# A change to a kernel

A Trainium2 kernel in Tile. Each change is traced through the code before it is run; then its result is given, and at the end why.

## The inputs

From the reference program:

~~~python
D_MODEL = 2048
BATCH = 1
SEQ = 256
DEPTH = 1
GRID_W = 64
CTX_LEN = 256
D_MIX = D_MODEL
HG_WIDTH = D_MIX // 2
HG_HEADS = 8
HG_DK = HG_WIDTH // HG_HEADS
HG_DV = HG_WIDTH // HG_HEADS
HG_CHUNK = 64
RG_WIDTH = D_MIX - HG_WIDTH
RG_BLOCKS = 8
RG_BW = RG_WIDTH // RG_BLOCKS
RG_CONV = 4
RG_C = 8.0
FFN_CONV = 3
D_FF = 11 * D_MODEL // 4
N_PROJ = 5 * HG_WIDTH + 2 * RG_WIDTH
EPS = 1e-6
kernel_name = "hybrid_hgrn2_rglru_dit_trunk"
_first_inputs = setup_inputs
_narrow_inputs = setup_inputs
~~~

The reference program's inputs, by name, type and shape:

~~~text
x: float32 [1, 256, 2048]
c: float32 [1, 2048]
ctx: float32 [1, 256, 2048]
c_ctx: float32 [2048]
w_mod: float32 [1, 2048, 12288]
b_mod: float32 [1, 12288]
norm_g: float32 [1, 4, 2048]
w_in: float32 [1, 2048, 7168]
hg_lower_bounds: float32 [1, 2, 1024]
hg_norm_g: float32 [1, 1024]
rg_conv_w: float32 [1, 4, 1024]
rg_conv_b: float32 [1, 1024]
rg_wa: float32 [1, 2, 8, 128, 128]
rg_ba: float32 [1, 2, 1024]
rg_wx: float32 [1, 2, 8, 128, 128]
rg_bx: float32 [1, 2, 1024]
rg_lambda: float32 [1, 2, 1024]
w_out: float32 [1, 2048, 2048]
ffn_w_up: float32 [1, 2048, 11264]
ffn_conv_w: float32 [1, 3, 11264]
ffn_conv_b: float32 [1, 11264]
ffn_w_down: float32 [1, 5632, 2048]
~~~

## The kernel

This version passes the check below.

~~~python
from contextlib import ExitStack
import numpy as np
import concourse.bass as bass
import concourse.tile as tile
from concourse import mybir
from concourse._compat import with_exitstack
F32 = mybir.dt.float32
F32R = mybir.dt.float32r
U8 = mybir.dt.uint8
AF = mybir.ActivationFunctionType
OP = mybir.AluOpType
PSUM = bass.MemoryType.PSUM
D = 2048
KC = D // 128
T = 256
NH = 8
DFF = 11 * D // 4
NJ = DFF // 128
GW = 64
GR = T // GW
EPS = 1e-6
_SM = {}
_off = 0
for _n, _w in (("c", 32), ("g", 64), ("bm", 96), ("lb", 16), ("hg", 8), ("cw", 32), ("cb", 8),
               ("ba", 16), ("bx", 16), ("lam", 16), ("fw", 3 * 2 * NJ), ("fb", 2 * NJ)):
    _SM[_n] = _off
    _off += _w
SMALL = _off
EARLY = [("rx", 0), ("rx", 1), ("rx", 2), ("zf", 0), ("zb", 0), ("v", 0)]
ORDER = [("q", 0), ("zf", 1), ("zb", 1), ("rx", 3), ("v", 1), ("q", 1),
         ("zf", 2), ("zb", 2), ("rg", 0), ("rx", 4), ("v", 2), ("q", 2),
         ("zf", 3), ("zb", 3), ("rg", 1), ("rx", 5), ("v", 3), ("q", 3),
         ("zf", 4), ("zb", 4), ("rg", 2), ("v", 4), ("q", 4),
         ("zf", 5), ("zb", 5), ("rg", 3), ("v", 5), ("q", 5),
         ("zf", 6), ("zb", 6), ("rg", 4), ("rx", 6), ("v", 6), ("q", 6),
         ("zf", 7), ("zb", 7), ("rg", 5), ("v", 7), ("q", 7),
         ("rx", 7), ("g", 0), ("g", 1), ("g", 2), ("rg", 6), ("g", 3), ("g", 4), ("g", 5), ("rg", 7), ("g", 6), ("g", 7)]
BASE = {"q": 0, "zf": 8, "zb": 16, "v": 24, "g": 32, "rx": 40, "rg": 48}
@with_exitstack
def dit_block_kernel(
    ctx: ExitStack,
    tc: tile.TileContext,
    small: bass.AP,
    xs: bass.AP,
    xr: bass.AP,
    rows: bass.AP,
    wmod: bass.AP,
    wearly: bass.AP,
    win: bass.AP,
    wout: bass.AP,
    wup: bass.AP,
    wdn: bass.AP,
    wgate: bass.AP,
    ident_d: bass.AP,
    masks_d: bass.AP,
    sel_d: bass.AP,
    out: bass.AP,
):
    nc = tc.nc
    ctx.enter_context(tc.manual_schedule())
    pe, act, dve, pool = nc.tensor, nc.scalar, nc.vector, nc.gpsimd
    def sub(t, off, dims):
        return bass.AP(tensor=t.tensor, offset=t.offset + off, ap=[list(t.ap[0])] + dims)
    cp = ctx.enter_context(tc.tile_pool(name="cp", bufs=1))
    wp = ctx.enter_context(tc.tile_pool(name="wp", bufs=1))
    mp = ctx.enter_context(tc.tile_pool(name="mp", bufs=2))
    psm = ctx.enter_context(tc.tile_pool(name="psm", bufs=3, space=PSUM))
    psl = ctx.enter_context(tc.tile_pool(name="psl", bufs=2, space=PSUM))
    pss = ctx.enter_context(tc.tile_pool(name="pss", bufs=1, space=PSUM))
    psx = ctx.enter_context(tc.tile_pool(name="psx", bufs=1, space=PSUM))
    def mbank():
        return psm.tile([128, 512], F32, name="mb", tag="mb")
    def lbank():
        return psl.tile([128, 512], F32, name="lv", tag="lv")
    turn = {"s": 0}
    def sbank(which=None):
        if which is None:
            which = turn["s"] = 1 - turn["s"]
        return pss.tile([128, 512], F32, name="sd", tag=f"sd{which}")
    def xbank():
        return psx.tile([128, 512], F32, name="xb", tag="xb")
    sm = cp.tile([128, SMALL], F32, name="sm")
    nc.sync.dma_start(sm, small)
    def P(name, k=0, n=1):
        o = _SM[name] + k
        return sm[:, o:o + n]
    ident = cp.tile([128, 128], F32, name="ident")
    masks = cp.tile([128, 7, 128], U8, name="masks")
    sel = cp.tile([4, 2], F32, name="sel")
    ones = cp.tile([128, 1], F32, name="ones")
    dve.memset(ones, 1.0)
    entries = []
    gens = []
    halves = []
    fetched, ring = {}, {}
    state = {"next": 0, "split": 0, "fetch": 0}
    H = 1024
    LATER = object()
    BACK = ("rg_all", "mod2_all", "mod2_sum", "norms", "mix_gen", "transposes", "gate2", "second_norm", "gate_rows",
            "first_norm")
    RING = 3
    DEPTH = 5
    LEAD = 4
    def add_entry(**e):
        e["half0"] = len(halves)
        e["nh"] = e.get("nh", 2)
        halves.extend((len(entries), h) for h in range(e["nh"]))
        entries.append(e)
    def fetch(upto=None):
        while state["fetch"] < (upto or len(entries)):
            j = state["fetch"]
            if j >= RING:
                e = entries[j - RING]
                if state["next"] <= j - RING if e["nh"] == 0 else state["split"] < e["half0"] + e["nh"]:
                    return
            fetched[j] = wp.tile([128, D], F32, name="wf", tag="wf", bufs=RING)
            n = entries[j]["nh"] * H or D
            nc.sync.dma_start(fetched[j][:, :n], entries[j]["src"])
            state["fetch"] += 1
    def split_to(k, lo=dve):
        while state["split"] <= min(k, len(halves) - 1):
            j, h = halves[state["split"]]
            if j not in fetched:
                return
            wh = wp.tile([128, H], F32R, name="wh", tag="wh", bufs=DEPTH)
            wl = wp.tile([128, H], F32R, name="wl", tag="wl", bufs=DEPTH)
            w = fetched[j][:, h * H:(h + 1) * H]
            if entries[j].get("hi") == "dve":
                dve.tensor_copy(wh, w)
            else:
                act.activation(wh, w, AF.Copy)
            lo.tensor_tensor(wl, w, wh.bitcast(F32), op=OP.subtract)
            ring[state["split"]] = (wh, wl)
            state["split"] += 1
            fetch()
    def step(which=None):
        later = []
        for g in which or list(gens):
            try:
                if next(g) is LATER:
                    later.append(g)
            except StopIteration:
                gens.remove(g)
        for g in later:
            try:
                next(g)
            except StopIteration:
                gens.remove(g)
    def alive(*names):
        return [g for g in gens if g.__name__ in names]
    def drain():
        while gens:
            step()
    def run(upto):
        while state["next"] < upto:
            i = state["next"]
            e = entries[i]
            for name in e.get("after", ()):
                while alive(name):
                    step(alive(name))
            for c in range(e["nt"]):
                split_to(e["half0"] + c * e["nh"] // e["nt"] + LEAD)
                if "pre" in e:
                    e["pre"](c)
                step()
                e["mm"](c, (lambda h: ring[e["half0"] + h]) if e["nh"] else fetched[i])
            if e.get("done"):
                e["done"]()
            state["next"] += 1
            fetch()
    def run_group(n):
        i = state["next"]
        ps = [entries[i + b]["view"]() for b in range(n)]
        for kc in range(KC):
            for b in range(n):
                k = entries[i + b]["half0"]
                entries[i + b]["mmk"](ps[b], kc, lambda h: ring[k + h], kc)
        for b in range(n):
            entries[i + b]["done"]()
        state["next"] += n
    def tasks_after(gen):
        gens.insert(sum(g.__name__ not in BACK for g in gens), gen)
    def add_s1(src, h, n, after, view=None, hi="act", order=range(KC)):
        box = {}
        nt = n // 128
        per = KC // nt
        def start():
            box["ps"] = mbank()[:, :n] if view is None else view()
            return box["ps"]
        def mmk(ps, kc, get, i):
            wh, wl = get(kc // 8)
            w = slice(kc % 8 * 128, (kc % 8 + 1) * 128)
            hh, hl = h["hh"][:, kc, :n], h["hl"][:, kc, :n]
            pe.matmul(ps, wh[:, w], hh, start=(i == 0), stop=False)
            pe.matmul(ps, wh[:, w], hl, start=False, stop=False)
            pe.matmul(ps, wl[:, w], hh, start=False, stop=(i == KC - 1))
        def mm(c, get):
            if c == 0:
                start()
            for i in range(c * per, (c + 1) * per):
                mmk(box["ps"], order[i], get, i)
        def done():
            g = after(box["ps"])
            if g is not None:
                tasks_after(g)
        add_entry(src=src, nt=nt, mm=mm, mmk=mmk, view=start, done=done, hi=hi)
    pre = ExitStack()
    hp = tc.tile_pool(name="hp", bufs=1, side="right")
    hpool = hp.__enter__()
    h1 = {"hh": hpool.tile([128, KC, 512], F32R, name="hh"), "hl": hpool.tile([128, KC, 512], F32R, name="hl")}
    lp_ = tc.tile_pool(name="oyp", bufs=1)
    oyp = lp_.__enter__()
    oy = oyp.tile([128, KC, T], F32, name="oy")
    ot, yt = oy[:, :NH, :], oy[:, NH:, :]
    tp = pre.enter_context(tc.tile_pool(name="tp", bufs=1))
    xt = [oy.rearrange("p (k a) t -> p k (a t)", a=2), tp.tile([128, KC // 2, 512], F32, name="xt")]
    def xk(kc, n=1):
        h, k = divmod(kc, KC // 2)
        return xt[h][:, k:k + n, :] if n > 1 else xt[h][:, k, :]
    mod1 = {}
    def add_mod1(g, q, after, whole):
        rows = 2 if whole else 4
        def mm(c, get):
            if q == 0:
                mod1["ps"] = sbank(g // 4)
            ps = mod1["ps"][0:rows, :]
            for k in range(4):
                if whole:
                    pe.matmul(ps, cs[:, :, 4 * q + k], get[:, k * 512:(k + 1) * 512],
                              start=(q == 0 and k == 0), stop=(q == 3 and k == 3))
                    continue
                wh, wl = get(k // 2)
                cc = c4[:, 4 * q + k, :]
                s = slice(k % 2 * 512, (k % 2 + 1) * 512)
                pe.matmul(ps, cc, wh[:, s], start=(q == 0 and k == 0), stop=False)
                pe.matmul(ps, cc, wl[:, s], start=False, stop=(q == 3 and k == 3))
        def done():
            if q == 3:
                tasks_after(after(mod1["ps"], sel if rows == 4 else ident[0:2, 0:2]))
        add_entry(src=wmod[g, q], nt=1, nh=0 if whole else 2, mm=mm, done=done)
    s1 = cp.tile([128, 2, KC], F32, name="s1")
    sh1 = cp.tile([128, 2, KC], F32, name="sh1")
    def mod1_sums(ps, sel):
        n = sel.shape[0]
        sb = tp.tile([4, 512], F32, name="msb", tag="msb", bufs=2)[0:n, :]
        act.activation(sb, ps[0:n, :], AF.Copy)
        yield
        yield
        for j in range(4):
            pe.matmul(ps[:, 2 * j:2 * j + 2], sb[:, j * 128:(j + 1) * 128], sel, start=True, stop=True)
        yield
        return ps[:, 0:8].rearrange("p (j w) -> p w j", w=2)
    def mod1_shift(g):
        def gen(ps, sel):
            v = yield from mod1_sums(ps, sel)
            b = P("bm", 4 * g, 4)[:, None, :].to_broadcast([128, 2, 4])
            dve.tensor_tensor(sh1[:, :, 4 * g:4 * g + 4], v, b, op=OP.add)
        return gen
    def mod1_scale(g):
        def h1_gen(ps, sel):
            v = yield from mod1_sums(ps, sel)
            b = P("bm", 16 + 4 * g, 4)[:, None, :].to_broadcast([128, 2, 4])
            g0 = P("g", 4 * g, 4)[:, None, :].to_broadcast([128, 2, 4])
            d = s1[:, :, 4 * g:4 * g + 4]
            dve.tensor_tensor(d, v, b, op=OP.add)
            dve.scalar_tensor_tensor(d, d, 1.0, g0, op0=OP.add, op1=OP.mult)
            yield
            while not xdone:
                yield
            for kc in range(4 * g, 4 * g + 4):
                f = tp.tile([128, 512], F32, name="hf", tag="hf", bufs=2)
                for w in range(2):
                    t = slice(w * 256, (w + 1) * 256)
                    act.activation(h1["hh"][:, kc, t], xk(kc)[:, t], AF.Identity,
                                   bias=sh1[:, w, kc:kc + 1], scale=s1[:, w, kc:kc + 1])
                    (pool if 0 < g < 3 else dve).tensor_scalar(
                        f[:, t], xk(kc)[:, t], s1[:, w, kc:kc + 1], sh1[:, w, kc:kc + 1], op0=OP.mult, op1=OP.add)
                dve.tensor_tensor(h1["hl"][:, kc, :], f, h1["hh"][:, kc, :].bitcast(F32), op=OP.subtract)
                if kc % 2:
                    yield
        return h1_gen
    early = {}
    rgsrc, raws = {}, {}
    def add_early(g, third):
        def mm(c, get):
            wh, wl = get(0)
            b = 2 * third + c
            if g == 0:
                early[b] = (mbank, mbank, mbank, lbank, lbank, xbank)[b]()
            for k in range(4):
                kc = 4 * g + k
                w = slice(c * 512 + k * 128, c * 512 + (k + 1) * 128)
                pe.matmul(early[b], wh[:, w], h1["hh"][:, kc, :], start=(kc == 0), stop=False)
                pe.matmul(early[b], wh[:, w], h1["hl"][:, kc, :], start=False, stop=False)
                pe.matmul(early[b], wl[:, w], h1["hh"][:, kc, :], start=False, stop=(kc == KC - 1))
        def done():
            if g == 3:
                for b in range(2 * third, 2 * third + 2):
                    name, i = EARLY[b]
                    tasks_after(rx_raw(i, early[b]) if name == "rx" else raw(name, early[b]))
        add_entry(src=wearly[g, third], nt=2, nh=1, mm=mm, done=done, after=("h1_gen",))
    due = iter((14, 16, 18, 22, 24, 26, 29, 31, 32, 32, 32, 32))
    todo = [(g, third) for g in range(4) for third in range(3)]
    n = next(due)
    for i in range(32):
        g, q = divmod(i, 4)
        g, kind = divmod(g, 2)
        add_mod1(4 * kind + g, q, (mod1_shift, mod1_scale)[kind](g), i < 12)
        while todo and n == i + 1:
            add_early(*todo.pop(0))
            n = next(due, None)
    n_start = len(entries)
    afters = {
        "rx": lambda b, ps: rx_raw(b, ps), "rg": lambda b, ps: rgate_gen(b, ps), "zf": lambda h, ps: z_gen(h, 0, ps),
        "zb": lambda h, ps: z_gen(h, 1, ps), "v": lambda h, ps: v_gen(h, ps), "q": lambda h, ps: q_gen(h, ps),
        "g": lambda h, ps: g_gen(h, ps)}
    for i, (name, b) in enumerate(ORDER):
        add_s1(win[i], h1, 512 if name in ("rx", "zf", "zb", "v") else 256,
               lambda ps, name=name, b=b: afters[name](b, ps), hi="dve" if name == "rg" else "act")
    n_close = len(entries) - 2
    n_g = len(entries)
    mix = {}
    last = [0, 1, 2, 3, 4, 5, 8, 9, 10, 11, 12, 13, 14, 15, 6, 7]
    for n in range(KC):
        add_s1(wout[n], mix, 256, lambda ps, n=n: out_gen(n, ps), order=last if n == 0 else range(KC))
    n_out = len(entries)
    h2 = {}
    upbox = {}
    def up_view(j, half):
        def f():
            upbox[j, half] = (mbank, lbank)[half]()[:, :T + 2]
            return upbox[j, half]
        return f
    for j in range(NJ):
        add_s1(wup[j], h2, T + 2, lambda ps: None, view=up_view(j, 0))
        add_s1(wup[NJ + j], h2, T + 2, lambda ps, j=j: up_gen(j), view=up_view(j, 1))
    n_up = len(entries)
    dn = {}
    def down_mm(half, kc, tb, wh, wl):
        ah, al = dn[half * NJ + kc]
        t = slice(tb * 128, (tb + 1) * 128)
        for a, w, first, last in ((ah, wh, True, False), (ah, wl, False, False), (al, wh, False, True)):
            for n in range(2):
                s = slice(n * 512, (n + 1) * 512)
                pe.matmul(dn["ps" + str(half)][tb * 2 + n], a[:, t], w[:, s],
                          start=(kc == 0 and first), stop=(kc == NJ - 1 and last))
    def add_down(half, u):
        def mm(c, get):
            kc = 2 * u + c
            if u == 0 and c == 0:
                dn["ps" + str(half)] = [lbank(), lbank(), sbank(), sbank()] if half == 0 else \
                    [xbank(), mbank(), mbank(), mbank()]
            last = u >= NJ // 2 - 2 and half == 1
            if not last:
                for tb in range(2):
                    down_mm(half, kc, tb, *get(c))
                dn.pop(half * NJ + kc)
            elif u == NJ // 2 - 2:
                dn["w", c] = get(c)
            else:
                for k in range(4):
                    down_mm(half, NJ - 4 + k, c, *(dn["w", k] if k < 2 else get(k - 2)))
                tasks_after(down_gen(1, [2 * c, 2 * c + 1]))
        def pre(c):
            k = half * NJ + 2 * u + c + 2
            if k < 2 * NJ:
                act_split(k)
        def done():
            if u == NJ // 2 - 1:
                if half == 0:
                    tasks_after(down_gen(0, range(4)))
        add_entry(src=wdn[half, u], nt=2, mm=mm, done=done, pre=pre)
    for half in range(2):
        for u in range(NJ // 2):
            add_down(half, u)
    nc.sync.dma_start(sel, sel_d)
    fetch()
    def load_x(q):
        nc.sync.dma_start(xk(4 * q, 4), xs[:, 4 * q:4 * q + 4, :])
    load_x(0)
    nc.sync.dma_start(ident, ident_d)
    mf32 = tp.tile([128, 7 * 128], F32, name="mf32")
    cs = cp.tile([128, 2, KC], F32, name="cs")
    c4 = cp.tile([128, KC, 4], F32R, name="c4")
    sg = tp.tile([128, 32], F32, name="csg")
    act.activation(sg, P("c", 0, 32), AF.Sigmoid)
    dve.tensor_tensor(cs.rearrange("p w k -> p (w k)"), sg, P("c", 0, 32), op=OP.mult)
    cv = cs.rearrange("p w k -> p k w")
    c4v = c4.rearrange("p k (w s) -> p k w s", s=2)
    act.activation(c4v[:, :, :, 0], cv, AF.Copy)
    dve.tensor_tensor(c4v[:, :, :, 1], cv, c4v[:, :, :, 0].bitcast(F32), op=OP.subtract)
    lb = cp.tile([128, 2 * NH], F32, name="lb")
    oml = cp.tile([128, 2 * NH], F32, name="oml")
    sp4, sp8 = P("c", 0, 16), P("c", 16, 16)
    def gate_consts():
        ss_ = tp.tile([128, 16], F32, name="lbs")
        se = tp.tile([128, 16], F32, name="lbe")
        sr = tp.tile([128, 16], F32, name="lbr")
        la = tp.tile([128, 16], F32, name="la")
        lu = tp.tile([128, 16], F32, name="lu")
        lz = tp.tile([128, 16], F32, name="lz")
        lp = tp.tile([128, 16], F32, name="lp")
        lam = P("lam", 0, 16)
        act.activation(la, lam, AF.Abs)
        act.activation(lu, la, AF.Sigmoid, scale=-1.0)
        dve.tensor_tensor(ss_, P("lb", 0, 16), P("lb", 0, 16), op=OP.subtract)
        yield
        act.activation(se, ss_, AF.Exp)
        dve.tensor_scalar(lz, lu, -1.0, 2.0, op0=OP.mult, op1=OP.add)
        dve.reciprocal(lz, lz)
        dve.tensor_tensor(lz, lz, lu, op=OP.mult)
        dve.tensor_tensor(lu, lz, lz, op=OP.mult)
        yield
        dve.reciprocal(sr, se)
        dve.tensor_tensor(se, se, sr, op=OP.mult)
        dve.tensor_tensor(lb, se, se, op=OP.subtract)
        dve.tensor_scalar(oml, lb, -1.0, 1.0, op0=OP.mult, op1=OP.add)
        yield
        dve.tensor_scalar(lp, lu, 2.0 / 17, 2.0 / 15, op0=OP.mult, op1=OP.add)
        for m in (13, 11, 9, 7, 5, 3, 1):
            dve.tensor_tensor(lp, lp, lu, op=OP.mult)
            dve.tensor_scalar(lp, lp, 2.0 / m, None, op0=OP.add)
            if m % 4 == 1:
                yield
        dve.tensor_tensor(lp, lp, lz, op=OP.mult)
        dve.tensor_scalar(la, lam, -1.0, 0.0, op0=OP.mult, op1=OP.max)
        dve.tensor_tensor(lp, lp, la, op=OP.add)
        dve.tensor_scalar(sp4, lp, 4.0, None, op0=OP.mult)
        dve.tensor_scalar(sp8, lp, -8.0, None, op0=OP.mult)
    dummy = cp.tile([128, 1], F32, name="dummy")
    def sqrt_table():
        act.activation(dummy, ones, AF.Sqrt)
    def rsqrt(dst, src, scale, t1, t2):
        dve.tensor_scalar(t1, src, scale, EPS, op0=OP.mult, op1=OP.add)
        act.activation(t2, t1, AF.Sqrt)
        dve.reciprocal(dst, t2)
        dve.tensor_tensor(t2, dst, dst, op=OP.mult)
        dve.scalar_tensor_tensor(t2, t2, -0.5, t1, op0=OP.mult, op1=OP.mult)
        dve.scalar_tensor_tensor(dst, t2, 1.5, dst, op0=OP.add, op1=OP.mult)
    rq = cp.tile([128, 3, 16], F32, name="rq")
    def token_sums(sqs, nb, bank=sbank):
        ps = bank()
        for b in range(nb):
            for i, sq in enumerate(sqs):
                pe.matmul(ps[:, b:b + 1], sq[:, b * 128:(b + 1) * 128], ones,
                          start=(i == 0), stop=(i == len(sqs) - 1))
        return ps[:, :nb]
    def spread(cols, nb, bank=sbank):
        ps = bank()
        for b in range(nb):
            pe.matmul(ps[:, b * 128:(b + 1) * 128], cols[:, b:b + 1].to_broadcast([128, 128]), ident,
                      start=True, stop=True)
        return ps[:, :nb * 128]
    xdone = []
    def first_norm():
        qs = tp.tile([128, 2, 512], F32, name="qs0")
        for q in range(4):
            if q < 3:
                load_x(q + 1)
            for i in range(4 * q, 4 * q + 4, 2):
                sq = tp.tile([128, 2, 512], F32, name="sq", tag="sq", bufs=2)
                act.activation(sq, xk(i, 2), AF.Square)
                if i:
                    dve.tensor_tensor(qs, qs, sq, op=OP.add)
                else:
                    dve.tensor_copy(qs, sq)
            yield
        dve.tensor_tensor(qs[:, 0, :], qs[:, 0, :], qs[:, 1, :], op=OP.add)
        nc.sync.dma_start(mf32, masks_d)
        yield
        yield
        sums = token_sums([qs[:, 0, :]], 4, lbank)
        yield
        c = rq[:, :, 0:4]
        rsqrt(c[:, 0, :], sums, 1.0 / D, c[:, 1, :], c[:, 2, :])
        yield
        pb = spread(c[:, 0, :], 4, lbank)
        yield
        rb0 = tp.tile([128, 512], F32, name="rb0")
        act.activation(rb0, pb, AF.Copy)
        for kc in range(KC):
            pool.tensor_tensor(xk(kc), xk(kc), rb0, op=OP.mult)
        xdone.append(1)
        yield from gate_consts()
    gens.append(first_norm())
    oyf = oy.rearrange("p k t -> p (k t)")
    def raw(name, ps):
        o = {"zf": 0, "zb": 512, "v": 1024}[name]
        act.activation(oyf[:, o:o + 512], ps, AF.Copy)
        raws[name] = oyf[:, o:o + 512]
        return
        yield
    fdone = set()
    def rx_raw(b, ps):
        if b < 7:
            o = {0: 8, 1: 6, 2: 14, 3: 12, 4: 6, 5: 14, 6: 6}[b] * T
            t = oyf[:, o:o + 512]
        else:
            while NH - 1 not in fdone:
                yield
            t = hq.tile([128, 2, 512], F32, name="f", tag="f", bufs=1)[:, 0, :]
        act.activation(raster(t[:, :T]), colmaj(ps[:, :T]), AF.Copy)
        act.activation(t[:, T:], ps[:, T:], AF.Copy)
        rgsrc[b] = t
    def raster(t):
        return t.rearrange("p (r w) -> p w r", r=GR)
    def colmaj(t):
        return t.rearrange("p (w r) -> p w r", r=GR)
    run(n_start)
    while alive("gen", "h1_gen", "raw", "rx_raw"):
        step()
    pool.tensor_copy(masks.rearrange("p l t -> p (l t)"), mf32)
    pre.close()
    gg1 = cp.tile([128, KC], F32, name="gg1")
    s2 = cp.tile([128, KC], F32, name="s2")
    sh2 = cp.tile([128, KC], F32, name="sh2")
    mod2 = {}
    def mod2_fetch(u):
        g, kc = divmod(u, KC)
        if 8 + g < 24 and u not in mod2:
            mod2[u] = mp.tile([128, 512], F32, name="wm", tag="wm", bufs=5)
            nc.sync.dma_start(mod2[u], wmod[8 + g, kc // 4][:, (kc % 4) * 512:(kc % 4 + 1) * 512])
    def mod2_acc(g, acc):
        for kc in range(KC):
            u = KC * g + kc
            for ahead in range(5):
                mod2_fetch(u + ahead)
            w = mod2.pop(u)
            cc = cs[:, 0, kc:kc + 1]
            if kc == 0:
                dve.tensor_scalar(acc, w, cc, None, op0=OP.mult)
            else:
                dve.scalar_tensor_tensor(acc, w, cc, acc, op0=OP.mult, op1=OP.add)
            yield
    def mod2_gen():
        for g in range(12):
            acc = mp.tile([128, 512], F32, name="macc", tag="macc", bufs=2)
            yield from mod2_acc(g, acc)
            gens.append(mod2_sum(g, acc))
    def mod2_sum(g, acc):
        yield
        yield
        yield
        ps = xbank()
        for j in range(4):
            pe.matmul(ps[:, j:j + 1], acc[:, j * 128:(j + 1) * 128], ones, start=True, stop=True)
        v = rq[:, g % 2, 8:12]
        act.activation(v, ps[:, 0:4], AF.Copy)
        yield
        kind, k0 = divmod(g, 4)
        k0 *= 4
        d = (gg1, sh2, s2)[kind][:, k0:k0 + 4]
        dve.tensor_tensor(d, v, P("bm", 32 + 4 * g, 4), op=OP.add)
        if kind == 0:
            dve.tensor_tensor(d, d, P("g", 16 + k0, 4), op=OP.mult)
        if kind == 2:
            dve.scalar_tensor_tensor(d, d, 1.0, P("g", 32 + k0, 4), op0=OP.add, op1=OP.mult)
    def mod2_all():
        g = mod2_gen()
        due = 0.0
        while True:
            i = state["next"]
            due += 1.2 if i < n_g - NH else 0.4 if i < n_g else 1.0
            while due >= 1:
                due -= 1
                try:
                    next(g)
                except StopIteration:
                    return
            yield
    ssq = cp.tile([128, 2 * NH], F32, name="ssq")
    hp2_cm = tc.tile_pool(name="hp2", bufs=1, side="right")
    hq = hp2_cm.__enter__()
    pc = hq.tile([128, 2, T], F32, name="pc")
    pool.memset(pc, 1.0)
    wgs = {}
    def wg_fetch(b):
        if b < NH:
            wgs[b] = hq.tile([128, 4, 128], F32, name="wg", tag="wg")
            nc.sync.dma_start(wgs[b], wgate[b])
    ydone = set()
    def rg_all():
        for b in range(NH):
            while b not in rgsrc:
                yield
            yield from rg_chain(b, rgsrc[b].rearrange("p (a t) -> p a t", a=2))
            ydone.add(b)
            wg_fetch(b + 1)
    def rg_chain(b, x):
        xc = hq.tile([128, 2, T], F32, name="xc", tag="xc")
        dve.tensor_scalar(xc, x, P("cw", 16 + b), P("cb", b), op0=OP.mult, op1=OP.add)
        for j, o, i in ((0, slice(2, T), slice(0, T - 2)), (1, slice(1, T), slice(0, T - 1)),
                        (3, slice(0, T - 1), slice(1, T))):
            dve.scalar_tensor_tensor(xc[:, :, o], x[:, :, i], P("cw", 8 * j + b), xc[:, :, o], op0=OP.mult, op1=OP.add)
            if j == 0:
                yield
        yield
        yield
        xf = xc.rearrange("p a t -> p (a t)")
        for d in range(2):
            k = 8 * d + b
            r, iv, th, t = (hq.tile([128, 512], F32, name=n, tag=n) for n in ("r", "iv", "th", "t"))
            for w, dst, bn in ((0, r, "ba"), (1, iv, "bx")):
                pg = sbank()
                pe.matmul(pg, wgs[b][:, 2 * d + w, :], xf, start=True, stop=True)
                act.activation(dst, pg, AF.Sigmoid, bias=P(bn, k))
            yield
            act.activation(th, r, AF.Tanh, scale=sp4[:, k:k + 1])
            act.activation(r, r, AF.Exp, scale=sp8[:, k:k + 1])
            pool.tensor_tensor(iv, iv, xf, op=OP.mult)
            yield
            pool.tensor_scalar(r, r, 0.5, 0.5, op0=OP.mult, op1=OP.add)
            yield
            dve.scalar_tensor_tensor(t, th, 1.0, r, op0=OP.add, op1=OP.mult)
            dve.scalar_tensor_tensor(r, t, 2.0, r, op0=OP.subtract, op1=OP.mult)
            dve.tensor_scalar(t, r, -2.0, -1.0, op0=OP.mult, op1=OP.add)
            yield
            act.activation(th, th, AF.Sqrt)
            pool.tensor_tensor(r, r, iv, op=OP.mult)
            yield
            dve.scalar_tensor_tensor(th, th, -2.0, r, op0=OP.mult, op1=OP.mult)
            if d == 0:
                dve.tensor_tensor_scan(r[:, T:], t[:, T:], th[:, T:], 0.0, op0=OP.mult, op1=OP.add)
                dve.tensor_tensor_scan(yt[:, b, :], t[:, :T], th[:, :T], r[:, 511:512], op0=OP.mult, op1=OP.add)
            else:
                dve.tensor_tensor_scan(r[:, ::-1], t[:, ::-1], th[:, ::-1], 0.0, op0=OP.mult, op1=OP.add)
            yield
        pool.tensor_tensor(yt[:, b, :], yt[:, b, :], r[:, :T], op=OP.add)
    def rgate_gen(b, ps):
        while b not in ydone:
            yield
        gl = cp.tile([128, T], F32, name="gl", tag="gl", bufs=1)
        act.activation(raster(gl), colmaj(ps), AF.Gelu_apprx_tanh)
        yield
        pool.tensor_tensor(yt[:, b, :], yt[:, b, :], gl, op=OP.mult)
    wg_fetch(0)
    gens.append(rg_all())
    gens.append(mod2_all())
    hd = {}
    def z_gen(h, d, ps):
        if d == 0:
            hd[h] = {"f": hq.tile([128, 2, 512], F32, name="f", tag="f", bufs=1) if h else
                     oyf[:, :1024].rearrange("p (a t) -> p a t", a=2),
                     "k": hq.tile([128, 2, 512], F32, name="k", tag="k", bufs=2)}
        f, k = hd[h]["f"], hd[h]["k"]
        act.activation(k[:, d, :], ps, AF.Sigmoid, scale=-1.0)
        act.activation(f[:, d, :], ps, AF.Sigmoid)
        yield
        o, l = oml[:, 8 * d + h:8 * d + h + 1], lb[:, 8 * d + h:8 * d + h + 1]
        dve.tensor_scalar(f[:, d, :], f[:, d, :], o, l, op0=OP.mult, op1=OP.add)
        dve.tensor_scalar(k[:, d, :], k[:, d, :], o, None, op0=OP.mult)
    def v_gen(h, ps):
        if h:
            vt = hq.tile([128, 512], F32, name="vt", tag="vt")
            act.activation(vt, ps, AF.Copy)
            yield
        else:
            vt = ps
        pt = xbank()
        for j in range(4):
            pe.transpose(pt[:, j * 128:(j + 1) * 128], vt[:, j * 128:(j + 1) * 128], ident)
        v = hq.tile([128, 4, 128], F32, name="v", tag="v", bufs=2)
        act.activation(v.rearrange("p a b -> p (a b)"), pt, AF.Copy)
        hd[h]["v"] = v
    gens.append(z_gen(0, 0, raws["zf"]))
    gens.append(z_gen(0, 1, raws["zb"]))
    gens.append(v_gen(0, raws["v"]))
    def q_gen(h, ps):
        while h and h - 1 in hd:
            yield
        q = hq.tile([128, T], F32, name="q", tag="q")
        act.activation(q, ps, AF.Silu)
        yield from tree(h, q)
    def tree(h, q):
        f, k, v = hd[h]["f"], hd[h]["k"], hd[h]["v"]
        qa = hq.tile([128, 2, T], F32, name="qa", tag="qa")
        ks = hq.tile([128, T], F32, name="ks", tag="kc", bufs=3)
        ad = hq.tile([128, 2, 128], F32, name="ad", tag="ad")
        dve.tensor_tensor(ks, k[:, 0, :T], k[:, 1, :T], op=OP.add)
        dve.tensor_tensor(qa, f[:, :, :T], q[:, None, :].to_broadcast([128, 2, T]), op=OP.mult)
        dve.tensor_tensor_scan(pc[:, 0, T - 2::-1], f[:, 0, 511:T:-1], ones.to_broadcast([128, T - 1]), 1.0,
                               op0=OP.mult, op1=OP.mult)
        dve.tensor_tensor_scan(pc[:, 1, 1:], f[:, 1, T:511], ones.to_broadcast([128, T - 1]), 1.0, op0=OP.mult, op1=OP.mult)
        pool.tensor_tensor(k[:, :, T:], k[:, :, T:], pc, op=OP.mult)
        yield
        yield
        bank = lbank()
        for b in range(2):
            s = slice(b * 128, (b + 1) * 128)
            pe.matmul(bank[:, s], ks[:, s], q[:, s], start=True, stop=True)
        tt, ts = f, 512
        kc, qc = {}, {}
        def join(i):
            dve.copy_predicated(ad, masks[:, i:i + 1, :].to_broadcast([128, 2, 128]), levs.pop(i))
        levs = {}
        for i in range(10):
            hh = 1 << i
            n = T // (2 * hh)
            if 1 < i < 9:
                if i % 2:
                    bank = lbank()
                o = (i + 1) % 2 * T
                for b in range(2):
                    s = slice(b * 128, (b + 1) * 128)
                    pe.matmul(bank[:, o + b * 128:o + (b + 1) * 128], kc[i - 2][:, s], qc[i - 2][:, s],
                              start=True, stop=True)
                levs[i - 2] = bank[:, o:o + T].rearrange("p (a b) -> p a b", a=2)
                if i == 2:
                    first = bank[:, 0:T]
            if i == 3:
                act.activation(ad.rearrange("p a b -> p (a b)"), first, AF.Copy)
            elif i % 2 and i > 3:
                join(i - 4)
                join(i - 3)
            if i < 7:
                kv = sub(k, 0, [[2 * hh, n], [512 + hh, 2], [1, hh]])
                qv = sub(qa, hh, [[2 * hh, n], [T - hh, 2], [1, hh]])
                kc[i] = hq.tile([128, T], F32, name="kc", tag="kc", bufs=3)
                qc[i] = hq.tile([128, T], F32, name="qc", tag="qc", bufs=3)
                for dst, src in ((kc[i], kv), (qc[i], sub(qa, T, [[2 * hh, n], [hh - T, 2], [1, hh]]))):
                    act.activation(dst.rearrange("p (n a i) -> p n a i", a=2, i=hh), src, AF.Copy)
                yield LATER
                if i == 3:
                    join(0)
                pool.tensor_tensor(kv, kv, sub(tt, 1, [[2, n], [ts - 1, 2], [0, hh]]), op=OP.mult)
                dve.tensor_tensor(qv, qv, sub(tt, 0, [[2, n], [ts + 1, 2], [0, hh]]), op=OP.mult)
                tn = hq.tile([128, 2, n], F32, name=f"tn{i}", tag=f"tn{i % 2}")
                dve.tensor_tensor(tn, sub(tt, 0, [[ts, 2], [2, n]]), sub(tt, 1, [[ts, 2], [2, n]]), op=OP.mult)
                tt, ts = tn, n
                fdone.add(h)
            if i == 9:
                lev2 = lbank()
                pe.matmul(lev2[:, 0:128], k[:, 0, 0:128], qa[:, 0, 128:T], start=True, stop=True)
                pe.matmul(lev2[:, 128:T], k[:, 1, 128:T], qa[:, 1, 0:128], start=True, stop=True)
            yield
        ax = q.rearrange("p (a b) -> p a b", a=2)
        act.activation(ax.rearrange("p a b -> p (a b)"), lev2[:, :T], AF.Copy)
        qv = sub(qa, 128, [[T - 128, 2], [1, 128]])
        dve.tensor_tensor(qv, qv, sub(tt, 0, [[ts + 1, 2], [0, 128]]), op=OP.mult)
        yield
        pcx = lbank()
        for s in range(2):
            for d in range(2):
                pe.matmul(pcx[:, s * T:(s + 1) * T], k[:, d, T + s * 128:T + (s + 1) * 128], qa[:, d, :],
                          start=(d == 0), stop=(d == 1))
        ac = qa
        act.activation(ac.rearrange("p a b -> p (a b)"), pcx, AF.Copy)
        yield
        po = lbank()[:, :T]
        for b in range(2):
            t = slice(b * 128, (b + 1) * 128)
            for i, (vi, m) in enumerate(((2, ac[:, 0, t]), (3, ac[:, 1, t]), (b, ad[:, b, :]), (1 - b, ax[:, 1 - b, :]))):
                pe.matmul(po[:, t], v[:, vi, :], m, start=(i == 0), stop=(i == 3))
        act.activation(ot[:, h, :], po, AF.Copy)
        sq = qa[:, 0, :]
        act.activation(sq, po, AF.Square)
        yield
        pq = lbank()
        for b in range(2):
            pe.matmul(pq[:, b:b + 1], sq[:, b * 128:(b + 1) * 128], ones, start=True, stop=True)
        dve.tensor_copy(ssq[:, 2 * h:2 * h + 2], pq[:, 0:2])
        del hd[h]
        hdone.add(h)
    def head_norm(h0, n):
        s = slice(2 * h0, 2 * (h0 + n))
        rsqrt(rso[:, s], ssq[:, s], 1.0 / 128, rq[:, 0, s], rq[:, 1, s])
    rso = cp.tile([128, 2 * NH], F32, name="rso")
    def g_gen(h, ps):
        sg = cp.tile([128, T], F32, name="gl", tag="gl", bufs=1)
        act.activation(sg, ps, AF.Silu)
        while h not in normed:
            yield
        dve.scalar_tensor_tensor(ot[:, h, :], ot[:, h, :], P("hg", h), sg, op0=OP.mult, op1=OP.mult)
        pb = spread(rso[:, 2 * h:2 * h + 2], 2)
        dve.tensor_tensor(ot[:, h, :], ot[:, h, :], pb, op=OP.mult)
    normed, hdone = set(), set()
    def norms():
        while NH - 2 not in hdone:
            yield
        yield
        head_norm(0, NH - 1)
        normed.update(range(NH - 1))
        while NH - 1 not in hdone:
            yield
        yield
        head_norm(NH - 1, 1)
        normed.add(NH - 1)
    gens.append(norms())
    run(n_close)
    while alive("q_gen", "norms", "rg_all", "rgate_gen", "rx_raw"):
        step()
    hp2_cm.__exit__(None, None, None)
    mix_cm = tc.tile_pool(name="mixp", bufs=1)
    mixp = mix_cm.__enter__()
    mix["hh"] = mixp.tile([128, KC, T], F32R, name="mh")
    mix["hl"] = mixp.tile([128, KC, T], F32R, name="ml")
    def mix_split(k):
        a, b = (raster, colmaj) if k < NH else ((lambda x: x), (lambda x: x))
        hi, lo, v = a(mix["hh"][:, k, :]), a(mix["hl"][:, k, :]), b(oy[:, k, :])
        act.activation(hi, v, AF.Copy)
        (pool if k % 3 == 1 else dve).tensor_tensor(lo, v, hi.bitcast(F32), op=OP.subtract)
    def mix_gen():
        for k in (0, 1, 2, 3, 4, 5, 8, 9, 10, 11, 12, 13, 14, 15):
            mix_split(k)
            if k % 4 == 3:
                yield
    gens.append(mix_gen())
    run(n_g)
    while alive("g_gen", "mix_gen"):
        step()
    mix_split(6)
    mix_split(7)
    hp.__exit__(None, None, None)
    def transposes():
        for tb in range(2):
            for q in range(4):
                pt = sbank()
                for j in range(4):
                    pe.transpose(pt[:, j * 128:(j + 1) * 128], x1[:, 4 * q + j, tb * 128:(tb + 1) * 128], ident)
                act.activation(x1t[:, tb, q * 512:(q + 1) * 512], pt, AF.Copy)
                yield
    def act_split(k):
        kc = k % NJ
        ah, al = (ap_.tile([128, T], F32R, name=n, tag=n, bufs=4) for n in ("ah", "al"))
        act.activation(ah, actt[:, kc, :], AF.Copy)
        dve.tensor_tensor(al, actt[:, kc, :], ah.bitcast(F32), op=OP.subtract)
        dn[k] = (ah, al)
    def up_gen(j):
        while not normed2:
            yield
        t = upp.tile([128, 2, T], F32, name="ut", tag="ut", bufs=2)
        u = mp.tile([128, 512], F32, name="macc", tag="macc", bufs=2).rearrange("p (w t) -> p w t", w=2)
        b = upp.tile([128, 2, 2], F32, name="ub", tag="ub", bufs=2)
        for w in range(2):
            ch = w * NJ + j
            p = upbox.pop((j, w))
            dve.tensor_tensor(u[:, w, :], p[:, :T], rb2, op=OP.mult)
            dve.tensor_scalar(b[:, w, 0:1], p[:, T:T + 1], -1.0, None, op0=OP.mult)
            dve.scalar_tensor_tensor(b[:, w, 1:2], b[:, w, 0:1], fws[:, ch:ch + 1], P("fb", ch), op0=OP.mult, op1=OP.add)
            act.activation(t[:, w, :], u[:, w, :], AF.Identity, bias=b[:, w, 1:2], scale=P("fw", 2 * NJ + ch))
        yield
        for w in range(2):
            ch = w * NJ + j
            dve.scalar_tensor_tensor(t[:, w, 1:], u[:, w, :T - 1], P("fw", ch), t[:, w, 1:], op0=OP.mult, op1=OP.add)
            dve.scalar_tensor_tensor(t[:, w, :T - 1], u[:, w, 1:], P("fw", 4 * NJ + ch), t[:, w, :T - 1],
                                     op0=OP.mult, op1=OP.add)
            e = t[:, w, 0::T - 1]
            w02 = sub(sm, _SM["fw"] + ch, [[4 * NJ, 2]])
            dve.scalar_tensor_tensor(e, w02, b[:, w, 0:1], e, op0=OP.mult, op1=OP.add)
        yield
        act.activation(t[:, 0, :], t[:, 0, :], AF.Gelu_apprx_tanh)
        pool.tensor_tensor(actt[:, j, :], t[:, 0, :], t[:, 1, :], op=OP.mult)
    xq = ctx.enter_context(tc.tile_pool(name="xq", bufs=1, side="right"))
    h2_cm = tc.tile_pool(name="h2p", bufs=1, side="right")
    h2p = h2_cm.__enter__()
    x1 = xq.tile([128, KC, T], F32, name="x1")
    nc.sync.dma_start(x1, xr)
    op_cm = tc.tile_pool(name="op", bufs=1, side="right")
    opp = op_cm.__enter__()
    mg = oy
    sacc = opp.tile([128, T], F32, name="sacc")
    sqs = {}
    def out_gen(n, ps):
        sqs[n] = opp.tile([128, T], F32, name="sqm", tag="sqm", bufs=2) if n else sacc
        act.activation(sqs[n], ps, AF.Square)
        if 0 < n < KC - 1:
            pool.tensor_tensor(sacc, sacc, sqs[n], op=OP.add)
        if n == KC - 1:
            sqrt_table()
        act.activation(mg[:, n, :], ps, AF.Identity, scale=gg1[:, n:n + 1])
        return
        yield
    run(n_out)
    fws = masks.rearrange("p l t -> p (l t)").bitcast(F32)[:, :2 * NJ]
    pool.tensor_tensor(fws, P("fw", 0, 2 * NJ), P("fw", 2 * NJ, 2 * NJ), op=OP.add)
    pool.tensor_tensor(fws, fws, P("fw", 4 * NJ, 2 * NJ), op=OP.add)
    pool.tensor_scalar(fws, fws, -1.0, None, op0=OP.mult)
    h2["hh"] = h2p.tile([128, KC, T + 2], F32R, name="h2h")
    h2["hl"] = h2p.tile([128, KC, T + 2], F32R, name="h2l")
    drain()
    rb = opp.tile([128, T], F32, name="rb2")
    c = rq[:, :, 0:2]
    rsqrt(c[:, 0, :], token_sums([sacc, sqs[KC - 1]], 2), 1.0 / D, c[:, 1, :], c[:, 2, :])
    pb = spread(c[:, 0, :], 2)
    v = sh2[:, :, None].to_broadcast([128, KC, 2])
    act.activation(h2["hh"][:, :, T:], v, AF.Copy)
    split_to(entries[n_out + 2]["half0"], lo=pool)
    act.activation(rb, pb, AF.Copy)
    def residual(eng, ks):
        s = slice(ks[0], ks[-1] + 1)
        eng.tensor_tensor(mg[:, s, :], mg[:, s, :], rb[:, None, :].to_broadcast([128, len(ks), T]), op=OP.mult)
        eng.tensor_tensor(x1[:, s, :], x1[:, s, :], mg[:, s, :], op=OP.add)
    def scaled(ks):
        for n in ks:
            act.activation(h2["hh"][:, n, :T], x1[:, n, :], AF.Identity, scale=s2[:, n:n + 1])
            dve.scalar_tensor_tensor(h2["hl"][:, n, :T], x1[:, n, :], s2[:, n:n + 1],
                                     h2["hh"][:, n, :T].bitcast(F32), op0=OP.mult, op1=OP.subtract)
    residual(dve, range(0, 1))
    residual(pool, range(11, 16))
    residual(dve, range(1, 3))
    dve.tensor_tensor(h2["hl"][:, :, T:], v, h2["hh"][:, :, T:].bitcast(F32), op=OP.subtract)
    scaled(range(0, 1))
    residual(dve, range(3, 7))
    scaled(range(1, 3))
    residual(dve, range(7, 11))
    scaled(range(3, 16))
    for ks in (range(0, 4), range(4, 8), range(8, 12), range(12, 16)):
        s = slice(ks[0], ks[-1] + 1)
        act.activation(mg[:, s, :], x1[:, s, :], AF.Square)
        if ks[0]:
            pool.tensor_tensor(mg[:, 0:4, :], mg[:, 0:4, :], mg[:, s, :], op=OP.add)
    qs = mp.tile([128, 512], F32, name="macc", tag="macc", bufs=2)
    pool.tensor_tensor(qs, mg[:, 0:2, :].rearrange("p k t -> p (k t)"), mg[:, 2:4, :].rearrange("p k t -> p (k t)"),
                       op=OP.add)
    normed2 = []
    def second_norm():
        yield
        yield
        c = rq[:, :, 2:4]
        rsqrt(c[:, 0, :], token_sums([qs[:, :T], qs[:, T:]], 2), 1.0 / D, c[:, 1, :], c[:, 2, :])
        yield
        act.activation(rb2, spread(c[:, 0, :], 2), AF.Copy)
        normed2.append(1)
    gens.append(second_norm())
    run_group(2)
    rb2 = cp.tile([128, T], F32, name="gl", tag="gl", bufs=1)
    op_cm.__exit__(None, None, None)
    mix_cm.__exit__(None, None, None)
    lp_.__exit__(None, None, None)
    ap_ = ctx.enter_context(tc.tile_pool(name="ap", bufs=1, reuse_waits="tile"))
    x1t = ap_.tile([128, 2, D], F32, name="x1t")
    actt = ap_.tile([128, NJ, T], F32, name="actt")
    x1f = x1.rearrange("p k t -> p (k t)")
    gacc = x1f[:, :D]
    up_cm = tc.tile_pool(name="upp", bufs=1, reuse_waits="tile")
    upp = up_cm.__enter__()
    gens.append(transposes())
    run(n_out + 12)
    def gate2():
        due = 0.0
        for g in range(4):
            for _ in mod2_acc(12 + g, gacc[:, g * 512:(g + 1) * 512]):
                due += 2.0
                while due >= 1:
                    due -= 1
                    yield
    gens.append(gate2())
    run(n_up - 2)
    act_split(0)
    act_split(1)
    run(n_up)
    drain()
    up_cm.__exit__(None, None, None)
    h2_cm.__exit__(None, None, None)
    dp = ctx.enter_context(tc.tile_pool(name="dp", bufs=1, reuse_waits="tile"))
    gt = dp.tile([128, D], F32, name="gt")
    yg = dp.tile([128, 2, D], F32, name="yg")
    gr = yg[:, 1, :]
    st, f2, f1 = rso[:, 0:8], rso[:, 8:12].rearrange("p (t n) -> p t n", t=2), rso[:, 12:14]
    def gate_rows():
        nc.sync.dma_start(gt, rows[0:1, :].to_broadcast([128, D]))
        nc.sync.dma_start(gr, rows[1:2, :].to_broadcast([128, D]))
        yield
        for n in range(4):
            s = slice(n * 512, (n + 1) * 512)
            ps = mbank()
            pe.matmul(ps, ones.to_broadcast([128, 128]), gacc[:, s], start=True, stop=True)
            dve.tensor_tensor(gt[:, s], ps, gt[:, s], op=OP.add)
            dve.tensor_tensor(gt[:, s], gt[:, s], gr[:, s], op=OP.mult)
            yield
    def down_gen(half, which):
        for i in which:
            ps = dn["ps" + str(half)][i]
            tb, n = divmod(i, 2)
            s = slice(half * 1024 + n * 512, half * 1024 + (n + 1) * 512)
            k = tb * 4 + half * 2 + n
            dve.tensor_tensor(yg[:, tb, s], ps, gt[:, s], op=OP.mult)
            if half == 0:
                yield
            sq = dp.tile([128, 512], F32, name="sqd", tag="sqd", bufs=2)
            act.activation(sq, ps, AF.Square, accum_out=st[:, k:k + 1])
        if half == 1:
            final(which[0] // 2)
    def final(tb):
        dve.tensor_tensor(f2[:, tb, :], st[:, 4 * tb:4 * tb + 2], st[:, 4 * tb + 2:4 * tb + 4], op=OP.add)
        dve.tensor_tensor(f1[:, tb:tb + 1], f2[:, tb, 0:1], f2[:, tb, 1:2], op=OP.add)
        k = slice(4 + tb, 5 + tb)
        rsqrt(rq[:, 0, k], f1[:, tb:tb + 1], 1.0 / D, rq[:, 1, k], rq[:, 2, k])
        for n in (3, 0, 1, 2):
            s = slice(n * 512, (n + 1) * 512)
            if n == 3:
                act.activation(yg[:, tb, s], yg[:, tb, s], AF.Identity, scale=rq[:, 0, k])
                pool.tensor_tensor(yg[:, tb, s], yg[:, tb, s], x1t[:, tb, s], op=OP.add)
            else:
                dve.scalar_tensor_tensor(yg[:, tb, s], yg[:, tb, s], rq[:, 0, k], x1t[:, tb, s],
                                         op0=OP.mult, op1=OP.add)
        for n in (0, 1, 2, 3):
            s = slice(n * 512, (n + 1) * 512)
            (nc.sync, act)[n % 2].dma_start(out[tb * 128:(tb + 1) * 128, s], yg[:, tb, s])
    sqrt_table()
    gens.append(gate_rows())
    run(len(entries))
    drain()
def _cols(a):
    a = np.asarray(a)
    return a.reshape(-1, 128).T
def _blocks(w):
    k, n = w.shape
    return w.reshape(k // 128, 128, n // 128, 128).transpose(2, 1, 0, 3).reshape(n // 128, 128, k)
def _layout(i):
    x = i["x"][0]
    cm = x.reshape(GR, GW, D).transpose(1, 0, 2).reshape(T, D)
    tok = np.concatenate([cm, i["ctx"][0]], axis=0)
    chan = lambda a: a.reshape(a.shape[0], KC, 128).transpose(2, 1, 0)
    small = np.concatenate([
        _cols(i["c"]), _cols(i["c_ctx"]), _cols(i["norm_g"]), _cols(i["b_mod"]), _cols(i["hg_lower_bounds"]),
        _cols(i["hg_norm_g"]), _cols(i["rg_conv_w"]), _cols(i["rg_conv_b"]), _cols(i["rg_ba"]),
        _cols(i["rg_bx"]), _cols(i["rg_lambda"]), _cols(i["ffn_conv_w"]), _cols(i["ffn_conv_b"])], axis=1)
    wmod = i["w_mod"][0].reshape(4, 4, 128, 24, 512).transpose(3, 0, 2, 1, 4).reshape(24, 4, 128, 2048)
    wdn = i["ffn_w_down"][0].reshape(NJ // 2, 2, 128, 2, 1024).transpose(3, 0, 2, 1, 4).reshape(2, NJ // 2, 128, 2048)
    wg = np.stack([i["rg_wa"][0], i["rg_wx"][0]], axis=1)
    wgate = wg.transpose(2, 3, 0, 1, 4).reshape(NH, 128, 4, 128)
    t = np.arange(128)
    xor = t[:, None] ^ t[None, :]
    masks = np.stack([(xor >= (1 << k)) & (xor < (2 << k)) for k in range(7)], axis=1)
    masks = masks.astype(np.float32).reshape(128, 7 * 128)
    win = _blocks(i["w_in"][0])
    we = np.stack([win[BASE[n] + b] for n, b in EARLY]).reshape(3, 2, 128, 4, 512)
    wearly = we.transpose(3, 0, 2, 1, 4).reshape(4, 3, 128, 1024)
    win = win[[BASE[n] + b for n, b in ORDER]]
    sel = np.array([[1, 0], [1, 0], [0, 1], [0, 1]], np.float32)
    rows = np.concatenate([i["b_mod"][:, 5 * D:], i["norm_g"][:, 3]], axis=0)
    return dict(
        small=small, xs=chan(tok), xr=chan(x), rows=rows, wmod=wmod, wearly=wearly, win=win,
        wout=_blocks(i["w_out"][0]), wup=_blocks(i["ffn_w_up"][0]), wdn=wdn, wgate=wgate,
        ident=np.eye(128, dtype=np.float32), masks=masks, sel=sel)
_INS = ["small", "xs", "xr", "rows", "wmod", "wearly", "win", "wout", "wup", "wdn", "wgate", "ident", "masks", "sel"]
def kernel(**inputs):
    import concourse.bacc as _bacc
    import concourse.tile as _tile
    from concourse import mybir as _mybir
    from concourse.bass_utils import run_bass_kernel_spmd as _run
    laid = _layout({k: np.asarray(v) for k, v in inputs.items()})
    nc = _bacc.Bacc("TRN2", target_bir_lowering=False, num_devices=1)
    arrays, args = {}, []
    for name in _INS:
        a = np.ascontiguousarray(laid[name])
        arrays[f"in_{name}_dram"] = a
        args.append(nc.dram_tensor(f"in_{name}_dram", a.shape, _mybir.dt.from_np(a.dtype), kind="ExternalInput").ap())
    args.append(nc.dram_tensor("out_0_dram", (T, D), _mybir.dt.float32, kind="ExternalOutput").ap())
    with _tile.TileContext(nc) as tc:
        dit_block_kernel(tc, *args)
    r = _run(nc, [arrays], core_ids=[0])
    return r.results[0]["out_0_dram"].reshape(1, T, D)
~~~

## The check

Each version is built for the chip and then run in the instruction-level simulator with its race detector on. The run must end, and the outputs must be finite and agree with the reference within bounds. A version can fail by a data race, a semaphore race, a deadlock, NaN or inf, wrong values, a read of memory that it has not written, or a refusal by the build. The simulator fills memory that was never written with NaN and refuses most reads of bytes that still belong to an earlier tile. Tile gives a tile its slot at its first write; tiles of one tag take their slots in the order in which the code first writes them, while other ready work may be reordered; a deadlock over slots is found when the kernel is built.

## Change 1, to the kernel above

~~~diff
--- before.py
+++ after.py
@@ -99,8 +99,8 @@
     BACK = ("rg_all", "mod2_all", "mod2_sum", "norms", "mix_gen", "transposes", "gate2", "second_norm", "gate_rows",
             "first_norm")
     RING = 3
-    DEPTH = 5
-    LEAD = 4
+    DEPTH = 4
+    LEAD = 2
     def add_entry(**e):
         e["half0"] = len(halves)
         e["nh"] = e.get("nh", 2)
~~~

### Trace

1. The single hunk changes two constants.
- `DEPTH = 4` sets `bufs` of tags `wh` and `wl`: [128, 1024] F32R tiles, one pair per weight half, now in four slots each.
- `LEAD = 2` sets how far `run` calls `split_to` ahead of the half being multiplied. `RING = 3` (tag `wf`) is unchanged. SBUF use falls by 2 × 4 KiB per partition, so space is no concern.

2. Ordinary entries in `run`: is every half split before its read, and is a slot reused only after its last reader is issued? `split_to(e["half0"] + c * e["nh"] // e["nt"] + LEAD)` precedes the multiply.
- For nt=2, nh=2, trip c=0 splits through half0+2 and c=1 through half0+3. `mm` reads half0 on the first trip and half0+1 on the second.
- For nt=4, the offsets c*2//4 are 0, 0, 1, 1, so the split end is +2, +2, +3, +3.
- Half0+4 would reuse half0's slot. It is first requested by the next entry at c=0, whose half0 is two larger, after this entry's matmuls were issued.

Closed by that `split_to` index.

3. Entries with other shapes. In `add_mod1`, nt=1 and nh=2, so c=0 splits through half0+2 and reads half0 and half0+1. In `add_early`, nh=1 and the offset c//2 is 0, so half0 is present. With nh=0, `fetched[i]` is used and no half is read. Nothing goes missing with the shorter lead.

4. The first `wout` entry has `order=last`: 0–5, 8–15, 6, 7. Trip c=0 reads kc 0–5, 8, 9, so halves 0 and 1. Trip c=1 ends with kc 6 and 7, in half 0. At c=1 the split has reached half0+3: four live halves, four slots. It fits exactly, and half0+4 comes only with the next entry.

5. The down tail keeps `dn["w", c] = get(c)` from the last but one entry and reads it in the last. Those are the final four halves, and `min(k, len(halves) - 1)` stops further splits. Four slots hold them, so this also closes.

6. `run_group(2)` contains no `split_to`; it relies on an earlier explicit one. Let K = `entries[n_out]["half0"]`. The group reads K and K+1 for entry n_out, K+2 and K+3 for n_out+1, with kc 0–7 using K and K+2 and kc 8–15 using K+1 and K+3. The explicit call is `split_to(entries[n_out + 2]["half0"], lo=pool)`, and that index is K+4.

7. Does that call really reach K+4? The last trip of `run(n_out)` is entry n_out-1, c=1: half0 is K-2, so the split ends at K-2+1+2 = K+1. The explicit call must then split K+2, K+3 and K+4. The stop is `if j not in fetched: return`, with K+4 in entry n_out+2. `fetch` admits that entry when entry n_out-1 is fully split, which it is, since K-1 was split earlier. The call therefore does not return early.

8. Slots at that point: K, K+1, K+2, K+3 fill the four of tag `wh`, and likewise `wl`. K+4 needs the slot of K. The readers of K are the matmuls in `run_group`, `pe.matmul(ps, wh[:, w], hh, start=(i == 0), stop=False)`, issued later in the code. At five slots K through K+4 fit exactly; four are one short.

9. Can the wait for K's slot be met? The K+4 write is `act.activation(wh, w, AF.Copy)`, on ScalarE, ahead of `act.activation(rb, pb, AF.Copy)` and ahead of `scaled`, whose `act.activation(h2["hh"][:, n, :T], ...)` supplies the moving operand of the group's matmuls. The Trainium skill's PSUM page says the ScalarE queue is strict FIFO, and the schedule here is manual. So the K+4 write waits for matmuls on K, those wait for `h2["hh"]`, and those writes stand behind the K+4 write on the same queue. The cycle closes.

10. Could an earlier release break the cycle? K's tile is still held in `ring` and read in `run_group`, so its release depends on those matmuls. The `wl` slot is short as well: the GpSimd subtract for K+4 needs `wl` of K, also read in `run_group`.

11. Weighing: the steady loops and both four-half cases fit. The up-projection prologue wants five live halves in four slots, on every schedule, with a circular wait between ScalarE and TensorE. No stale value is read first, because the overwrite waits. The forecast is a deadlock over slots, found when the kernel is built.

Verdict before the run: it deadlocks (chance of passing: 3 in 100).

### Result

The version deadlocked.

~~~text
DeadlockException: Deadlock detected!
Tile wh_7563 (needed by I-7565, InstActivation from kernel.py::131) is waiting for a slot of tag 'wh' (without tag= or offset=, a tile's tag is its name) of pool 'wp' (bufs=4); all of that tag's slots are held by wh_7465, wh_7498, wh_7553, wh_7557.
Tile wf_7734 (needed by I-7735, InstDMACopy from kernel.py::118) is waiting for a slot of tag 'wf' (without tag= or offset=, a tile's tag is its name) of pool 'wp' (bufs=3); all of that tag's slots are held by wf_7439, wf_7502, wf_7561.
If the tiles on a line above must be live at the same time, raise bufs= for their tag or give some of them another tag.
  line 1051, in kernel: with _tile.TileContext(nc) as tc:
~~~

## Trying a fix

Steps 8 and 9 found it. `wh_7563` is K+4; the holders `wh_7465`, `wh_7498`, `wh_7553`, `wh_7557` are K to K+3, filling bufs=4. `wf_7734` is a later fetch held up behind it. The explicit split must stop at K+3.

~~~diff
--- before.py
+++ after.py
@@ -885,5 +885,5 @@
     v = sh2[:, :, None].to_broadcast([128, KC, 2])
     act.activation(h2["hh"][:, :, T:], v, AF.Copy)
-    split_to(entries[n_out + 2]["half0"], lo=pool)
+    split_to(entries[n_out + 2]["half0"] - 1, lo=pool)
     act.activation(rb, pb, AF.Copy)
     def residual(eng, ks):
~~~

K+2 and K+3 take the slots of K-2 and K-1, whose matmuls come earlier, and `run_group(2)` reads only K to K+3. The next `run` trip splits K+4 to K+6 after those matmuls are issued, and no input of the group stands behind that wait. The fetch ring then moves on. The remaining risk is a second slot cycle in a later phase, but the recounted loops and the down tail fit four slots. Chance of passing: 93 in 100.

The patched version passed the check.

The pass confirms that the explicit prefetch was the only place in this version where the check failed with four slots; it tests no other lead and was not a run on a chip. The patch cures the fault and keeps both changed constants. It gives up one overlap: K+4 is no longer split ahead of the group. `DEPTH = 5` would supply the slot too, but takes back a line of the change.

## Why change 1 failed

A split ahead of `run_group(2)` may fill only as many slots as can be had without running any matmul of that group, because the group's moving operand is written later on the queue of the waiting split. The count comes from the code; the strict ScalarE FIFO is in the Trainium skill's PSUM page. Before the change, `DEPTH = 5` gave the half beyond the group a slot of its own.

On a chip. The build stops while the instructions are being ordered, so no program exists and nothing reaches a chip.

The trace in hindsight. Steps 6 to 9 decided it and hold: a fifth live half for four slots, with the slot's release behind the waiting activation. Step 9 rests on `manual_schedule` keeping code order, which no printed line defines; both results fit it. In step 11 "on every schedule" says too much: with the split of K+4 placed after the writes of the group's operand, four slots would do, so the deadlock belongs to the order of the code. Steps 2 to 5 are supported by the patched version, which passed with both constants of the change left as they are.

To carry over. When a ring of buffers is made shallower, count the live tiles at every explicit prefetch as well as in the steady loop. Under `manual_schedule`, a group that reads several entries together, after a prefetch one half beyond them, needs one slot more than the group itself when an operand that the matmuls on the slot to be reused need is written behind that prefetch on the same queue.
